# A change to a kernel

A Trainium2 kernel in raw Bass. Each change is traced through the code before it is run; then its result is given, and at the end why.

## The inputs

From the reference program:

~~~python
D_MODEL = 1024
BATCH = 1
SEQ = 512
DEPTH = 2
DEC_BATCH = 8
DEC_SEQ = 8
PAST_LEN = 2048
PAGE_SIZE = 128
N_MIXERS = 2
N_MLSTM = (DEPTH + 1) // 2
N_SWA = DEPTH // 2
MLSTM_HEADS = 4
MLSTM_DV = D_MODEL // MLSTM_HEADS
MLSTM_DK = MLSTM_DV // 2
MLSTM_CHUNK = 64
SWA_HEAD_DIM = 64
SWA_HEADS = D_MODEL // SWA_HEAD_DIM
SWA_KV_HEADS = 4
SWA_GROUP = SWA_HEADS // SWA_KV_HEADS
WINDOW = 128
ROT_DIM = SWA_HEAD_DIM // 4
ROPE_THETA = 500000.0
D_FF = 2816
CONV_W = 3
EPS = 1e-6
kernel_name = 'hybrid_mlstm_swa_convglu_step'
_drawn_inputs = setup_inputs
def setup_inputs(seed: int = 0) -> dict:
    key = jax.random.key(seed)
    ks = jax.random.split(key, 24)
    f32 = jnp.float32
    nrm = lambda k, shape, s: jax.random.normal(k, shape, f32) * s
    w_buf = min(WINDOW, PAST_LEN)
    mlstm_in_width = 2 * MLSTM_HEADS * MLSTM_DK + 2 * MLSTM_HEADS * MLSTM_DV + 2 * MLSTM_HEADS
    swa_in_width = (SWA_HEADS + 2 * SWA_KV_HEADS) * SWA_HEAD_DIM
    b_gates = jnp.concatenate([
        nrm(ks[0], (N_MLSTM, MLSTM_HEADS), 0.1),
        3.0 + nrm(ks[1], (N_MLSTM, MLSTM_HEADS), 0.1)], axis=-1)
    return {
        'x_prompt': nrm(ks[2], (BATCH, SEQ, D_MODEL), 1.0),
        'x_sample': nrm(ks[3], (DEC_BATCH, DEC_SEQ, D_MODEL), 1.0),
        'state_mlstm_C': nrm(ks[4], (N_MLSTM, DEC_BATCH, MLSTM_HEADS, MLSTM_DK, MLSTM_DV), 0.1),
        'state_mlstm_n': nrm(ks[5], (N_MLSTM, DEC_BATCH, MLSTM_HEADS, MLSTM_DK), 0.5),
        'state_mlstm_m': nrm(ks[6], (N_MLSTM, DEC_BATCH, MLSTM_HEADS), 1.0),
        'cache_swa_k': nrm(ks[7], (N_SWA, DEC_BATCH, w_buf, SWA_KV_HEADS, SWA_HEAD_DIM), 1.0),
        'cache_swa_v': nrm(ks[8], (N_SWA, DEC_BATCH, w_buf, SWA_KV_HEADS, SWA_HEAD_DIM), 1.0),
        'state_ffn_conv': nrm(ks[9], (DEPTH, DEC_BATCH, CONV_W - 1, D_FF), 1.0),
        'norm_mix': 1.0 + nrm(ks[10], (DEPTH, D_MODEL), 0.02),
        'norm_ffn': 1.0 + nrm(ks[11], (DEPTH, D_MODEL), 0.02),
        'w_mlstm_in': nrm(ks[12], (N_MLSTM, D_MODEL, mlstm_in_width), D_MODEL ** -0.5),
        'b_mlstm_gates': b_gates,
        'mlstm_head_norm': 1.0 + nrm(ks[13], (N_MLSTM, MLSTM_HEADS * MLSTM_DV), 0.02),
        'w_mlstm_out': nrm(ks[14], (N_MLSTM, MLSTM_HEADS * MLSTM_DV, D_MODEL), (MLSTM_HEADS * MLSTM_DV) ** -0.5),
        'w_swa_qkv': nrm(ks[15], (N_SWA, D_MODEL, swa_in_width), D_MODEL ** -0.5),
        'swa_q_norm': 1.0 + nrm(ks[16], (N_SWA, SWA_HEAD_DIM), 0.02),
        'swa_k_norm': 1.0 + nrm(ks[17], (N_SWA, SWA_HEAD_DIM), 0.02),
        'swa_sinks': nrm(ks[18], (N_SWA, SWA_HEADS), 0.5),
        'w_swa_out': nrm(ks[19], (N_SWA, SWA_HEADS * SWA_HEAD_DIM, D_MODEL), (SWA_HEADS * SWA_HEAD_DIM) ** -0.5),
        'w_ffn_up': nrm(ks[20], (DEPTH, D_MODEL, 2 * D_FF), D_MODEL ** -0.5),
        'ffn_conv_w': nrm(ks[21], (DEPTH, CONV_W, D_FF), CONV_W ** -0.5),
        'ffn_conv_b': nrm(ks[22], (DEPTH, D_FF), 0.02),
        'w_ffn_down': nrm(ks[23], (DEPTH, D_FF, D_MODEL), D_FF ** -0.5),
    }
def setup_inputs(seed=0):
    import zlib
    import numpy as np
    out = dict(_drawn_inputs(seed))
    spreads = {}
    factors = {'mlstm_head_norm': 4.544,
     'swa_q_norm': 8.0,
     'swa_k_norm': 2.834,
     'swa_sinks': 64.0,
     'ffn_conv_b': 4.068}
    for name, (base, spread) in spreads.items():
        noise = np.random.default_rng([zlib.crc32(name.encode()), seed]).standard_normal(out[name].shape)
        drawn = base * np.exp(spread * noise) if base else spread * noise
        out[name] = __import__('jax').numpy.asarray(drawn.astype(out[name].dtype))
    for name, factor in factors.items():
        out[name] = (out[name] * factor).astype(out[name].dtype)
    return out
~~~

## The kernel

This version passes the check below. Parts that the changes do not touch are left out, as marked.

~~~python
import concourse.bass as bass
from concourse import mybir
from contextlib import ExitStack
D = 1024
SEQ = 512
NB, TB = 8, 8
NS = NB * TB
T = SEQ + NS
HALF = T // 2
KD = D // 128
FF = 2816
KF = FF // 128
# ... lines 13 to 49 left out
def build(nc, I, O):
# ... lines 51 to 53 left out
    with ctx:
# ... lines 55 to 107 left out
        GM = sb("GM", [4, T], into=early)
# ... lines 109 to 117 left out
        Cst = sb("Cst", [128, 2, 4, DV + 1], into=ph)
# ... lines 119 to 204 left out
        hsem = {s: sem("head_" + s) for s in ("r", "d", "s", "ss", "es", "ws", "nraw", "nq", "q", "e", "w", "kwm", "u", "c", "num", "cs", "csi",
                                              "sq", "z", "f", "t", "g", "hi", "lo", "sat", "pad", "nin", "so")}
# ... lines 207 to 622 left out
        def _(pe):
# ... lines 624 to 784 left out
                nc.tensor.matmul(PS[:, 1, 0:RW], sel, R16[:, T:T + RW], start=True, stop=True).then_inc(hsem["r"], 1)
                nc.tensor.matmul(PS[:, 0, :], sel, R16[:, 0:SEQ], start=True, stop=False)
                nc.tensor.matmul(PS[:, 0, :].rearrange("p (i t) -> p i t", i=4), ident16[:, :],
                                 cm16[:, :].unsqueeze(1).to_broadcast([128, 4, 128]), start=False,
                                 stop=True).then_inc(hsem["d"], 1)
                for i in range(4):
                    m = nc.tensor.matmul(PS[:, 2, 128 * i:128 * (i + 1)], kT[:, h, 128 * i:128 * (i + 1)],
                                         qT[:, h, 128 * i:128 * (i + 1)], start=True, stop=True)
                m.then_inc(hsem["s"], 1)
            def head_states(h, chunks):
                for i in chunks:
                    if i >= 2:
                        pe.wait_ge(hsem["c"], 4 * h + i - 1)
                    elif h:
                        pe.wait_ge(hsem["f"], h)
                    else:
                        pe.wait_ge(hsem["nraw"], 2)
                    nc.tensor.matmul(PS[:, 4 + i % 2, 0:DV + 1], kw[:, i, 128 * h:128 * (h + 1)], vM[:, i, h, :],
                                     start=True, stop=True).then_inc(hsem["u"], 1)
            def head_old_memories(h):
                hb = h % 2
                pe.wait_ge(hsem["q"], h + 1)
                if h == 0:
                    pe.wait_ge(hsem["ws"], 1)
                pe.wait_ge(dC0[hb], 16 * (h // 2 + 1))
                nc.tensor.matmul(PS[:, 3, 0:DV + 1], wsP[:, h, :], vM[0:NS, 4, h, :], start=True, stop=False,
                                 skip_group_check=True)
                nc.tensor.matmul(PS[:, 3, DV:DV + 1], nqP[:, hb, :], ones[:, 0:1], start=False, stop=False,
                                 skip_group_check=True)
                for s in range(2):
                    for g in range(4):
                        nc.tensor.matmul(PS[32 * g:32 * (g + 1), 3, 0:DV], qsP[:, hb, s, 32 * g:32 * (g + 1)],
                                         C0[:, hb, 4 * s + g, :], start=False, stop=(s == 1), skip_group_check=True)
            def head_values(h):
                hb = h % 2
                pe.wait_ge(hsem["w"], h + 1)
                pe.wait_ge(hsem["c"], 4 * h + 4)
                for i in range(4):
                    out, nq = PS[:, 4 + i // 2, DV * (i % 2):DV * (i % 2 + 1)], PS[:, 3, DV + 1 + i:DV + 2 + i]
                    w = w4[:, hb, 128 * i:128 * (i + 1)]
                    nc.tensor.matmul(out, w, vM[:, i, h, 0:DV], start=True, stop=(i == 0), skip_group_check=True)
                    if i:
                        q = qr[:, hb, 128 * (i - 1):128 * i]
                        nc.tensor.matmul(out, q, Cst[:, hb, i - 1, 0:DV], start=False, stop=True,
                                         skip_group_check=True)
                    m = nc.tensor.matmul(nq, w, ones[:, 0:1], start=True, stop=(i == 0), skip_group_check=True)
                    if i:
                        m = nc.tensor.matmul(nq, q, Cst[:, hb, i - 1, DV:DV + 1], start=False, stop=True,
                                             skip_group_check=True)
                m.then_inc(hsem["num"], 1)
            def head_samples(h, rnd):
                if rnd == 0:
                    pe.wait_ge(free["o"], 2 * h + 2)
                    pe.wait_ge(hsem["kwm"], h + 1)
                else:
                    pe.wait_ge(hsem["csi"], 2 * h + 1)
                for i in range(2):
                    for g in range(2):
                        b = 4 * g + 2 * rnd + i
                        m = nc.tensor.matmul(PS[:, 6 + g, 256 * i:256 * (i + 1)], kwm[32 * g:32 * (g + 1), b, :],
                                             vM[32 * g:32 * (g + 1), 4, h, 0:DV], start=True, stop=True)
                m.then_inc(hsem["cs"], 1)
            def head_turn(h):
                pe.wait_ge(hsem["f"], h + 1)
                if h + 1 < MH:
                    pe.wait_ge(hsem["w"], h + 2)
                    pe.wait_ge(hsem["q"], h + 2)
                long, short = turn_banks(h)
                for e in range(2):
                    for tt in range(4):
                        nc.tensor.transpose(PS[:, long[e], 128 * tt:128 * (tt + 1)],
                                            ftok[:, tt, 128 * e:128 * (e + 1)], ident)
                    m = nc.tensor.transpose(PS[:, short, 128 * e:128 * (e + 1)], ftok[:, 4, 128 * e:128 * (e + 1)], ident)
                m.then_inc(hsem["t"], 1)
            head_scores(0)
            sample_weights()
            for h in range(MH):
                if h:
                    head_scores(h)
                gate_tile(2 * h)
# ... lines 865 to 873 stand in the diff
            def mout_part(u, ks, k_wait=None):
                fm_unit(pe, unit("mout", 0, u), ks, gated, pair(MOUT_PAIR[u]), ks[0] == 0, ks[-1] == KD - 1,
                        k_wait=k_wait, done=(ks[-1] == KD - 1), at=ks[0])
            def gated_ready(k):
                pe.wait_ge(hsem["lo"], k + 1)
            pe.wait_ge(res["mout"][0], 2)
            mout_part(0, range(6), gated_ready)
            pe.wait_ge(hsem["csi"], 2 * MH)
            mout_part(1, range(4))
            pe.wait_ge(hsem["f"], MH)
            nc.tensor.transpose(PS[0:36, 3, 2 * DK:3 * DK], nnew[:, :], ident)
            head_turn(MH - 1)
            def mout_half(hf, ks):
                num, slot, _ = unit("mout", 0, 2)
                pe.wait_ge(lo_ready, num + 1)
                for k in ks:
                    for a, b in THREE:
                        m = nc.tensor.matmul(pair(MOUT_PAIR[2])[:, hf, :], (wH, wL)[a][:, slot, 128 * k:128 * (k + 1)],
                                             gated(b, k)[:, HALF * hf:HALF * (hf + 1)],
                                             start=(k == 0 and (a, b) == THREE[0]),
                                             stop=(k == KD - 1 and (a, b) == THREE[2]))
                return m
            mout_part(1, range(4, 6))
            mout_half(0, range(6))
            mout_part(0, range(6, KD), gated_ready)
            mout_part(1, range(6, KD))
            pe.wait_ge(res["mout"][0], 4)
            mout_half(0, range(6, KD))
            pe.wait_ge(hsem["g"], 2 * MH)
            pe.wait_ge(hsem["nin"], 1)
            mout_half(1, range(KD)).then_inc(unit_used, 1)
            mout_part(3, range(KD))
            for u in range(4):
                pe.wait_ge(res["mout"][0], 4 + u + 1)
                fm_unit(pe, unit("mout", 1, u), range(KD), gated, pair(MOUT_PAIR[u]), True, True)
            pe_ffn(pe, 0)
            def column_sums():
                pe.wait_ge(res["down0"][1], 2 + KD)
                for tt in range(TT):
                    m = nc.tensor.matmul(PS[0:ROWS[tt], 5, tt:tt + 1], sqsum[:, 128 * tt:128 * tt + ROWS[tt]], ones[:, 0:1],
                                         start=True, stop=True)
                m.then_inc(nrm["ps"], 1)
            def group(g):
                kind, args = GROUPS[g]
                pe.wait_ge(asem["trA"], before_group(g))
                if g == 0:
                    pe.wait_ge(dKV, 16 * 7)
                    pe.wait_ge(nrm["rs"], 3)
                if kind == "cache":
                    for q in range(4):
                        J, b = divmod(4 * args + q, NB)
                        m = nc.tensor.transpose(PS[:, group_bank(g), 128 * q:128 * (q + 1)],
                                                Kc[:, b, 128 * J:128 * (J + 1)], ident)
                elif kind == "q":
                    c, tt = args
                    pe.wait_ge(asem["rope"], ROTATED[tt] if c else 2)
                    r = ROWS[tt]
                    for q in range(4):
                        m = nc.tensor.transpose(
                            PS[:, group_bank(g), 128 * q:128 * q + r],
                            qtok[0:r, tt, 512 * c + 128 * q:512 * c + 128 * (q + 1)],
                            ident[0:r, 0:r])
                else:
                    tt = args
                    pe.wait_ge(asem["rope"], 1)
                    r = ROWS[tt]
                    for J in range(2):
                        m = nc.tensor.transpose(PS[:, group_bank(g), 128 * J:128 * J + r],
                                                qtok[0:r, tt, 1024 + 128 * J:1024 + 128 * (J + 1)],
                                                ident[0:r, 0:r])
                m.then_inc(asem["tr"], 1)
            for c in range(3):
                for u in range(4):
                    if c == 2:
                        for g in BEFORE_UNIT[u]:
                            group(g)
                    num, slot, _ = unit("qkv", c, u)
                    pe.wait_ge(lo_ready, num + 1)
                    for tt in range(TT):
                        if u == 0:
# ... lines 954 to 1351 left out
        def _(dve):
# ... lines 1353 to 1438 left out
            chunks = GM[:, 0:SEQ].rearrange("p (i t) -> p i t", t=128)
            nc.vector.tensor_tensor(R[:, T:T + SEQ - 128].rearrange("p (i t) -> p i t", t=128),
                                    chunks[:, 0:3, 127:128].to_broadcast([4, 3, 128]), chunks[:, 1:4, :],
# ... lines 1442 to 1445 left out
            nc.vector.tensor_tensor(WS[:, 0:SEQ].rearrange("p (i t) -> p i t", t=128),
                                    LI[:, 0:SEQ].rearrange("p (i t) -> p i t", t=128),
                                    chunks[:, :, 127:128].to_broadcast([4, 4, 128]), ALU.subtract)
# ... lines 1449 to 1456 left out
                nc.vector.tensor_copy(sel16[32 * part:32 * part + 4, :], const("sel", 4))
            for j in range(4, 8):
                qk_out(j)
            dve.wait_ge(gsem["exps"], 1)
            link("V", dve, nc.vector.tensor_copy(R16[0:4, :], R[:, :]))
            link("V", dve, nc.vector.tensor_tensor(R[:, :], R[:, :], R16[0:4, :], ALU.subtract))
            link("V", dve, nc.vector.tensor_copy(Rm[:, :], R[:, :]))
            nc.vector.tensor_copy(R16[32:36, :], Rm[:, :])
            nc.vector.tensor_tensor(R16[64:68, :], R[:, :], Rm[:, :], ALU.subtract).then_inc(gsem["parts"], 1)
            for c in range(2):
                if c:
                    dve.wait_ge(gsem["tr"], 1)
                    nc.vector.tensor_copy(gcol[:, 0:4, :].rearrange("p a b -> p (a b)"), PS[:, 5, 0:32])
                    nc.vector.tensor_copy(gcol[0:NS, 4, :], PS[0:NS, 5, 32:40])
                    nc.vector.tensor_copy(e1c[:, :, :].rearrange("p a b -> p (a b)"), PS[:, 5, 40:60])
                    nc.vector.tensor_copy(n0T[:, :], PS[:, 5, 64:96]).then_inc(gsem["cols"], 1)
                    dve.wait_ge(gsem["cols"], 1)
                    dve.wait_ge(gsem["m_out"], 32)
                    nc.vector.tensor_copy(cm16[:, :], const("cmask"))
                    nc.vector.tensor_copy(bm16[:, :], const("bmask", NS))
                    for h in range(MH):
                        nc.vector.tensor_scalar(wsm[:, h, :], const("blk", NS), gcol[0:NS, 4, 4 + h:5 + h], None,
                                                ALU.mult)
                    nc.vector.memset(wsP[:, :, :], 0.0)
                    nc.vector.memset(qsP[:, :, :, :], 0.0)
                    nc.vector.memset(nqP[:, :, :], 0.0).then_inc(hsem["pad"], 1)
                for u in range(3):
                    split_dve(dve, ahead(unit("v", c, u)))
                for tt in range(TT):
                    tm_done(dve, "v", c, tt)
                    dst = vM[0:ROWS[tt], tt, 2 * c:2 * c + 2, 0:DV]
                    if tt < TT - 1:
                        m = nc.vector.tensor_scalar(dst, PS[:, tt, :].rearrange("p (h e) -> p h e", h=2),
                                                    xrs[:, tt:tt + 1], 1.0 / WSCALE, ALU.mult, ALU.mult)
                    else:
                        for j, (part, _) in enumerate(tm_parts(tt)):
                            m = nc.vector.tensor_scalar(dst[:, j, :], part, xrs[0:NS, tt:tt + 1], 1.0 / WSCALE,
                                                        ALU.mult, ALU.mult)
                    m.then_inc(free["v"], 1)
                split_dve(dve, ahead(unit("v", c, 3)))
            def spread(a):
                return a.rearrange("p (g s t) -> p s g t", s=4, t=TB)[:, 0:2]
            def by_group(a):
                return a.rearrange("p (s g t) -> p s g t", s=2, t=TB)
            def head_queries(h):
                hb = h % 2
                n0h = n0T[:, :].rearrange("p (s g h) -> p s g h", s=2, h=MH)[:, :, :, h:h + 1]
                dve.wait_ge(hsem["r"], h + 1)
                if h >= 2:
                    dve.wait_ge(hsem["num"], h - 1)
                own = qsP[:, hb, :, :].rearrange("p s (g r t) -> p s g r t", r=4, t=TB)
                for s in range(2):
                    m = nc.vector.tensor_tensor(own[:, s, :, s, :], by_group(qT[:, h, SEQ:T])[:, s],
                                                by_group(PS[:, 1, RW - NS:RW])[:, s], ALU.mult)
                link("V", dve, m)
                nc.vector.tensor_copy(dec[:, hb, 0:3],
                                      PS[:, 1, 0:SEQ - 128].rearrange("p (i t) -> p i t", t=128)[:, :, 127])
                nc.vector.tensor_copy(dec[:, hb, 3:3 + NB], samples(PS[:, 1, RW - NS:RW])[:, :, TB - 1])
                for s in range(2):
                    nc.vector.tensor_tensor(spread(nqP[:, hb, :])[:, s], own[:, s, :, s, :],
                                            n0h[:, s].to_broadcast([128, 4, TB]), ALU.mult)
                nc.vector.tensor_tensor(qr[:, hb, :], qT[:, h, 128:SEQ], PS[:, 1, 0:SEQ - 128],
                                        ALU.mult).then_inc(hsem["q"], 1)
            def head_weights(h):
                hb = h % 2
                dve.wait_ge(hsem["e"], h + 1)
                dve.wait_ge(hsem["s"], h + 1)
                nc.vector.tensor_tensor(w4[:, hb, :], w4[:, hb, :], PS[:, 2, :], ALU.mult).then_inc(hsem["w"], 1)
            def sample_vectors():
                dve.wait_ge(hsem["nraw"], 1)
                nc.vector.tensor_copy(nraw[:, :], PS[:, 4, 0:MH * NB]).then_inc(hsem["nraw"], 1)
            def sample_weights():
                dve.wait_ge(hsem["es"], 1)
                for h in range(MH):
                    m = nc.vector.tensor_tensor(spread(wsP[:, h, :]), by_group(ws64[:, h, :]),
                                                by_group(PS[0:NS, 3, 256 + NS * h:256 + NS * (h + 1)]), ALU.mult)
                m.then_inc(hsem["ws"], 1)
            def head_keys(h):
                if h:
                    dve.wait_ge(hsem["cs"], 2 * h)
# ... lines 1537 to 1548 stand in the diff
                        continue
                    dve.wait_ge(hsem["c"], 4 * h + i)
                    nc.vector.scalar_tensor_tensor(out=Cst[:, hb, i, :], in0=Cst[:, hb, i - 1, :],
                                                   scalar=dec[:, hb, i - 1:i], in1=PS[:, 4 + i % 2, 0:DV + 1],
                                                   op0=ALU.mult, op1=ALU.add).then_inc(hsem["c"], 1)
            def gate_input(t):
                dve.wait_ge(unit_used, SEG0["o"] + t + 1)
                o = so[:, t % 4, :]
                nc.vector.scalar_tensor_tensor(out=halves(o), in0=pair(3), scalar=-1.0 / WSCALE,
                                               in1=halves(rstd[:, :]), op0=ALU.mult, op1=ALU.mult).then_inc(free["o"], 1)
                dve.wait_ge(free["o"], t + 1)
                nc.vector.tensor_scalar(o, o, 88.0, None, ALU.min).then_inc(hsem["sat"], 1)
            def head_normaliser(h):
                dve.wait_ge(hsem["num"], h + 1)
                if h:
                    dve.wait_ge(hsem["f"], h)
                nc.vector.tensor_copy(stat[:, 1, :], PS[:, 3, DV:DV + TT]).then_inc(hsem["nq"], 1)
                dve.wait_ge(hsem["nq"], h + 1)
                link("V", dve, nc.vector.scalar_tensor_tensor(out=stat[:, 1, :], in0=stat[:, 1, :], scalar=EPS,
                                                              in1=stat[:, 1, :], op0=ALU.mult, op1=ALU.mult))
                link("V", dve, nc.vector.scalar_tensor_tensor(out=stat[:, 1, :], in0=e1c[:, :, h], scalar=EPS,
                                                              in1=stat[:, 1, :], op0=ALU.mult, op1=ALU.max))
            def head_stats(h):
                dve.wait_ge(hsem["sq"], h + 1)
                nc.vector.scalar_tensor_tensor(out=stat[:, 2, :], in0=stat[:, 0, :], scalar=1.0 / DV,
                                               in1=stat[:, 1, :], op0=ALU.mult, op1=ALU.add).then_inc(hsem["z"], 1)
            def head_new_memories(h, rnd):
                hb = h % 2
                dve.wait_ge(hsem["cs"], 2 * h + rnd + 1)
                if rnd == 0:
                    n0h = n0T[:, :].rearrange("p (b h) -> p b h", h=MH)[:, :, h]
                    nc.vector.tensor_copy(nnew[:, h:h + 1], Cst[:, hb, 3, DV:DV + 1])
                    link("V", dve, nc.vector.tensor_tensor(nmul[:, :], n0h, dec[:, hb, 3:3 + NB], ALU.mult))
                    nc.vector.tensor_tensor(nnew[:, 4:36].rearrange("p (b h) -> p b h", h=MH)[:, :, h], nmul[:, :],
                                            nraw[:, NB * h:NB * (h + 1)], ALU.add)
                for i in range(2):
                    for g in range(2):
                        b = 4 * g + 2 * rnd + i
                        m = nc.vector.scalar_tensor_tensor(
                            out=C0[:, hb, b, :], in0=C0[:, hb, b, :], scalar=dec[:, hb, 3 + b:4 + b],
                            in1=PS[:, 6 + g, 256 * i:256 * (i + 1)], op0=ALU.mult, op1=ALU.add)
                m.then_inc(hsem["csi"], 1)
            def head_gate(h):
                dve.wait_ge(hsem["t"], h + 1)
                dve.wait_ge(hsem["so"], 2 * h + 2)
                if h:
                    dve.wait_ge(hsem["lo"], 2 * h)
                long, short = turn_banks(h)
                for e in range(2):
                    nw, o = pd[:, 2 * h + e, 4:5], so[:, (2 * h + e) % 4, :]
                    nc.vector.scalar_tensor_tensor(out=hs[:, e, 0:SEQ], in0=PS[:, long[e], :], scalar=nw, in1=o[:, 0:SEQ],
                                                   op0=ALU.mult, op1=ALU.mult)
                    for s in range(2):
                        m = nc.vector.scalar_tensor_tensor(
                            out=by_group(hs[:, e, SEQ:T])[:, s], in0=spread(PS[:, short, 128 * e:128 * (e + 1)])[:, s],
                            scalar=nw, in1=by_group(o[:, SEQ:T])[:, s], op0=ALU.mult, op1=ALU.mult)
                    m.then_inc(hsem["g"], 1)
            def head_low(h):
                for e in range(2):
                    dve.wait_ge(hsem["hi"], 2 * h + e + 1)
                    nc.vector.tensor_tensor(gated(1, 2 * h + e), hs[:, e, :], gated(0, 2 * h + e),
                                            ALU.subtract).then_inc(hsem["lo"], 1)
            dve.wait_ge(gsem["kts"], 1)
            dve.wait_ge(hsem["pad"], 1)
            for h in range(MH):
                head_queries(h)
                if h == 0:
                    sample_vectors()
                head_weights(h)
                if h == 0:
# ... lines 1619 to 1631 stand in the diff
                head_new_memories(h, 1)
                head_stats(h)
            head_gate(MH - 1)
            head_low(MH - 1)
            dve.wait_ge(hsem["lo"], 2 * MH)
            dve_fm_res(dve, "mout", 1, 2, MOUT_PAIR)
            dve_ffn(dve, 0)
            def norm_rope(c):
                nh = 8 if c else 4
                c0 = 512 * QKV[c]
                x = qtok[:, :, c0:c0 + 64 * nh]
                x4 = x.rearrange("p t (h d) -> p t h d", d=HD)
                nc_ = nc.vector
                dve.wait_ge(free["qkv"], TT * (c + 2))
                out = rss[:, :, 0:nh]
                if c:
                    out = out.rearrange("p t (g a) -> p t a g", a=2)
                for tt in range(TT):
                    s = sqx(tt)[0:ROWS[tt], 0:64 * nh]
                    if c:
                        s = s.rearrange("p (a g d) -> p a g d", a=2, d=HD)
                    else:
                        s = s.rearrange("p (h d) -> p h d", d=HD)
                    m = nc_.tensor_reduce(out[0:ROWS[tt], tt], s, AX.X, ALU.add)
                m.then_inc(asem["rss"], 1)
                yield
                dve.wait_ge(asem["rs"], c + 1)
                link("V", dve, nc_.tensor_tensor(x4, x4, rss[:, :, 0:nh].unsqueeze(3).to_broadcast([128, TT, nh, HD]),
                                                 ALU.mult))
                yield
                if c == 0:
                    for tt in range(TT):
                        m = nc_.tensor_tensor(x4[:, tt, :, :], x4[:, tt, :, :],
                                              qw[:, 1, :].unsqueeze(1).to_broadcast([128, nh, HD]), ALU.mult)
                    link("V", dve, m)
                    yield
                lo, hi = x4[:, :, :, 0:8], x4[:, :, :, 8:16]
                turned = [rt[:, q, :, 0:8 * nh].rearrange("p t (h d) -> p t h d", d=8) for q in range(4)]
                for q, (u, name) in enumerate(((lo, "cos"), (hi, "sin"), (hi, "cos"), (lo, "sin"))):
                    table = qturn[:, q] if c else const(name).rearrange("p (t d) -> p t d", d=8)
                    m = nc_.tensor_tensor(turned[q], u, table.unsqueeze(2).to_broadcast([128, TT, nh, 8]), ALU.mult)
                link("V", dve, m)
                nc_.tensor_tensor(lo, turned[0], turned[1], ALU.subtract)
                m = nc_.tensor_tensor(hi, turned[2], turned[3], ALU.add)
                m.then_inc(asem["rope"], 1)
                yield
            def squares_summed(tt):
                src = sqx(tt)[0:ROWS[tt], 0:512].rearrange("p (a g d) -> p a g d", a=2, d=HD)
                return nc.vector.tensor_reduce(rss[0:ROWS[tt], tt, :].rearrange("p (g a) -> p a g", a=2), src,
                                               AX.X, ALU.add)
            def rotate(t0, t1):
                x4 = qtok[:, t0:t1, 512 * QKV[2]:512 * QKV[2] + 512].rearrange("p t (h d) -> p t h d", d=HD)
                if t1 == TT:
                    x = x4[0:NS, 0]
                    link("V", dve, nc.vector.tensor_tensor(x, x, rss[0:NS, 4, :].unsqueeze(2).to_broadcast([NS, 8, HD]),
                                                           ALU.mult))
                lo, hi = x4[:, :, :, 0:8], x4[:, :, :, 8:16]
                turned = [rt[:, q, t0:t1, 0:64].rearrange("p t (h d) -> p t h d", d=8) for q in range(4)]
                for q, u in enumerate((lo, hi, hi, lo)):
                    m = nc.vector.tensor_tensor(turned[q], u, qturn[:, q, t0:t1].unsqueeze(2)
                                                .to_broadcast([128, t1 - t0, 8, 8]), ALU.mult)
                link("V", dve, m)
                nc.vector.tensor_tensor(lo, turned[0], turned[1], ALU.subtract)
                nc.vector.tensor_tensor(hi, turned[2], turned[3], ALU.add).then_inc(asem["rope"], 1)
            dve.wait_ge(asem["cz"], 2)
            dve.wait_ge(dKV, 16 * 7)
            dve.wait_ge(asem["kz"], 16 * TB)
            nc.vector.tensor_scalar(nsinkb[:, :], sinkb[:, :], -1.0, None, ALU.mult)
            nc.vector.tensor_scalar(nsinkr[:, :], sinkr[:, :], -1.0, None, ALU.mult)
            for q, (name, w0) in enumerate((("cos", 0), ("sin", 8), ("cos", 8), ("sin", 0))):
                m = nc.vector.tensor_tensor(qturn[:, q], const(name).rearrange("p (t d) -> p t d", d=8),
                                            qw[:, 0, w0:w0 + 8].unsqueeze(1).to_broadcast([128, TT, 8]), ALU.mult)
            link("V", dve, m)
            steps = iter(())
            for c in range(3):
                next(steps, None)
                if c == 2:
                    for _ in steps:
                        pass
                for u in range(3 if c == 2 else 4):
# ... lines 1712 to 1799 left out
        def _(sp):
# ... lines 1801 to 1814 left out
            def tm(name, w, c0, chunks):
                with sp.Fori(0, chunks) as c:
# ... lines 1817 to 2014 left out
    I = {n: nc.dram_tensor("in_" + n, a.shape, f32, kind="ExternalInput").ap() for n, a in arrays.items()}
# ... lines 2016 to 2019 left out
~~~

## The check

Each version is built for the chip and then run in the instruction-level simulator with its race detector on. The run must end, and the outputs must be finite and agree with the reference within bounds. A version can fail by a data race, a semaphore race, a deadlock, NaN or inf, wrong values, a read of memory that it has not written, or a refusal by the build. The simulator fills memory that was never written with NaN and refuses most reads of bytes that still belong to an earlier tile. The race detector takes semaphore waits and drains, with what follows from them, as order. Queue order serves between TensorE's matmuls and transposes, except in the row-tile case below; on another engine it does not order a compute instruction's write after an earlier compute instruction's read, whatever the distance. It also counts as data races, when nothing orders them, two engines on one PSUM bank and 32-partition quadrant, reads included; two matmuls from different row tiles of one tiling mode into one bank and quadrant; and two Pool instructions in which different Q7 cores both read or both write the same 16 partitions, the cores being counted from each operand's start partition. A wait on an engine's compute instruction covers its earlier compute instructions. Most reads of SBUF or PSUM bytes last written under another tensor's name are refused, padding included.

## Change 1, to the kernel above

~~~diff
--- before.py
+++ after.py
@@ -865,9 +865,11 @@
                 head_states(h, (0, 1))
                 if h:
                     head_turn(h - 1)
-                head_states(h, (2, 3))
+                    head_states(h, (2, 3))
                 gate_tile(2 * h + 1)
                 head_old_memories(h)
+                if h == 0:
+                    head_states(h, (2, 3))
                 head_samples(h, 0)
                 head_values(h)
                 head_samples(h, 1)
@@ -1537,12 +1539,12 @@
                 nc.vector.tensor_tensor(kwm[:, :, :], kts[:, 128 * h:128 * (h + 1)].unsqueeze(1).to_broadcast([NS, NB, DK]),
                                         wsm[:, h, :].unsqueeze(2).to_broadcast([NS, NB, DK]), ALU.mult) \
                     .then_inc(hsem["kwm"], 1)
-            def head_states(h):
+            def head_states(h, chunks):
                 hb = h % 2
                 dve.wait_ge(hsem["q"], h + 1)
                 if h >= 2:
                     dve.wait_ge(c_out[hb], 32 * (h // 2))
-                for i in range(4):
+                for i in chunks:
                     dve.wait_ge(hsem["u"], 4 * h + i + 1)
                     if i == 0:
                         nc.vector.tensor_copy(Cst[:, hb, 0, :], PS[:, 4, 0:DV + 1]).then_inc(hsem["c"], 1)
@@ -1619,13 +1621,15 @@
                     sample_weights()
                 head_keys(h)
                 gate_input(2 * h)
-                head_states(h)
+                head_states(h, range(4) if h else (0, 1))
                 if h:
                     head_gate(h - 1)
                 split_dve(dve, ahead(unit("o", h // 2, 2 * (h % 2))))
                 if h:
                     head_low(h - 1)
                 gate_input(2 * h + 1)
+                if h == 0:
+                    head_states(h, (2, 3))
                 head_new_memories(h, 0)
                 split_dve(dve, ahead(unit("o", h // 2, 2 * (h % 2) + 1)))
                 head_normaliser(h)
~~~

### Trace

1. The hunks in order.
 - TensorE main loop: for h = 0, `head_states(h, (2, 3))` moves from before `gate_tile(2 * h + 1)` to after `head_old_memories(h)`. For h ≥ 1 it only moves inside `if h:`. It touches banks 4 and 5 and semaphores `c` and `u`.
 - VectorE `head_states` takes `chunks`; its loop becomes `for i in chunks`. It touches `Cst`, `dec`, banks 4/5, `u` and `c`.
 - VectorE main loop: at h = 0 the call is split into (0, 1) at the old place and (2, 3) between `gate_input(2 * h + 1)` and `head_new_memories(h, 0)`.

2. Could the counts disagree? TensorE still increments `u` in order 0, 1, 2, 3. VectorE waits `4 * h + i + 1`, so 1, 2, then 3, 4 at h = 0. `c` becomes 1 by the copy, 2 at i = 1, then 3 and 4. For h = 1 and h = 3, `range(4)` gives the former sequence. Each semaphore has the same single incrementing engine in the printed lines, so no wait can be met by a different increment.

3. Does the split deadlock at h = 0? TensorE: `gate_tile(0)`, states 0 and 1, `gate_tile(1)`, old memories (`q` ≥ 1, `ws` ≥ 1, `dC0`), state 2 (`c` ≥ 1), state 3 (`c` ≥ 2), then samples (`free["o"]` ≥ 2, `kwm` ≥ 1). VectorE: `q`, `ws` and `kwm` come first, then `gate_input(0)`, `c` to 2, a split, `gate_input(1)` needing the unit of `gate_tile(1)`, then `u` ≥ 3 and 4. Every one of these waits between TensorE and VectorE points to something earlier on the other queue. `head_values(0)` needs `c` ≥ 4, which VectorE gives before waiting on `cs`; `cs` = 1 comes from samples, which stand before `head_values`. No cycle appears among the printed lines; the body of `gate_tile` is left out.

4. PSUM reuse: state 2 rewrites bank 4 after `c` ≥ 1, when the copy of chunk 0 has read it; state 3 rewrites bank 5 after `c` ≥ 2. Old memories write bank 3, last read there by VectorE `sample_weights`, covered by `ws` ≥ 1. Values write banks 4/5 after `c` ≥ 4, which covers the reads of chunks 2 and 3. These close.

5. Does `gate_tile(1)` lose an ordering that `c` ≥ 2 gave? Formerly that wait also covered `gate_input(0)` reading `pair(3)`. Whether `gate_tile` waits on `free["o"]` itself stands in left-out lines, so this stays undecided.

6. Inside VectorE, chunk 2 waits `dve.wait_ge(hsem["c"], 4 * h + i)` = 2 before reading `Cst[:, 0, 1, :]`, and chunk 3 waits 3 before reading chunk 2. The write of `Cst[:, 0, 3, :]` raises `c` to 4. The question is who waits for that 4 before the next reader.

7. The next reader is `nc.vector.tensor_copy(nnew[:, h:h + 1], Cst[:, hb, 3, DV:DV + 1])` in `head_new_memories(0, 0)`. Its only preceding wait is `dve.wait_ge(hsem["cs"], 2 * h + rnd + 1)` = 1. Before the change, `gate_input(1)` stood between, with `dve.wait_ge(free["o"], t + 1)` = 2 on an instruction issued after chunk 3. That wait covered the chunk 3 write; the wait on `cs` covered it too, through TensorE's `free["o"]` ≥ 2.

8. After the change `gate_input(1)` is issued before chunk 3, so `free["o"]` = 2 says nothing about the chunk 3 write. `cs` = 1 comes from `head_samples(0, 0)`, behind waits `free["o"]` ≥ 2, `kwm` ≥ 1 and, from the queue, `c` ≥ 2. None reaches `c` = 4. TensorE's wait for 4 is in `head_values`, after the matmul that raises `cs` to 1. No link or drain stands between the chunk 3 `scalar_tensor_tensor` and the copy.

9. Does VectorE's queue suffice? The Trainium skill's VectorE page says the drain between operations does not make a same-engine read-after-write safe; a consecutive reader of the tail of a just-written tile saw stale columns. Here the column read is `DV`, the very last one of the 257 written. The kernel's own `link` calls and `c` waits treat such pairs as needing a semaphore. The access is unordered.

10. For h ≥ 1 chunk 3 still precedes `gate_input(2 * h + 1)`, so that pair stays covered.

11. Weighing: counts, PSUM reuse and visible waits close; step 5 is only possible. The write and read of `Cst[:, 0, 3, DV]` at h = 0 are unordered on every schedule. The forecast is a report of a data race on `Cst`.

Verdict before the run: it fails with a data race (chance of passing: 6 in 100).

### Result

The version failed with a data race.

~~~text
RaceCondition: Single-core race (core 0)
READ(Cst) without proper synchronization with prior op WRITE(Cst) which is DVE instruction #126, but this READ is only synchronized with DVE instructions through #125.
Prior Instruction I-7823 : DVE TensorScalarPtr wait:S[head_c]>=3 out=[dt.float32@Cst_set+771:[[2056, 128], [1, 257]]] in=[dt.float32@Cst_set+514:[[2056, 128], [1, 257]], dt.float32@dec_set+2:[[22, 128], [1, 1]], dt.float32@PS_set+2560:[[4096, 128], [1, 257]]] op0=AluOpType.mult reverse0=False op1=AluOpType.add reverse1=False apply_transpose=False is_tensor_scalar_addr=False is_scalar_tensor_tensor=True is_tensor_tensor_scan=False negate_second_output=False  update:S[head_c]++1
Current Instruction I-7825 : DVE TensorCopy wait:S[head_cs]>=1 out=[dt.float32@nnew_set:[[36, 128], [1, 1]]] in=[dt.float32@Cst_set+1027:[[2056, 128], [1, 1]]] 
~~~

## Why change 1 failed

Another version passed the same check. Against the failing version:

~~~diff
--- before.py
+++ after.py
@@ -1630,6 +1630,7 @@
                 gate_input(2 * h + 1)
                 if h == 0:
                     head_states(h, (2, 3))
+                    dve.wait_ge(hsem["c"], 4)
                 head_new_memories(h, 0)
                 split_dve(dve, ahead(unit("o", h // 2, 2 * (h % 2) + 1)))
                 head_normaliser(h)
~~~

At h = 0 the moved call `head_states(h, (2, 3))` makes the chunk 3 `scalar_tensor_tensor` the last VectorE instruction before `head_new_memories(0, 0)`. It writes `Cst[:, 0, 3, :]`, elements 771 to 1027 of the partition row, and raises `c` from 3 to 4. The next instruction, `nc.vector.tensor_copy(nnew[:, h:h + 1], Cst[:, hb, 3, DV:DV + 1])`, reads element 1027 after waiting only `cs` ≥ 1.

That `cs` increment comes from `head_samples(0, 0)`, whose printed waits reach `free["o"]` ≥ 2, `kwm` ≥ 1 and, by queue order, `c` ≥ 2. All of them belong to VectorE work before chunk 3. The message says so: write #126, synchronized through #125; #125 is likely the chunk 2 update, covered by the writer's own wait `c` ≥ 3.

In the passing kernel `gate_input(1)` followed chunk 3, and its wait `free["o"]` ≥ 2 covered the earlier write.

The repair `dve.wait_ge(hsem["c"], 4)` waits on chunk 3's own completion, so it is a cure. The VectorE page of the Trainium skill states that the drain does not make a same-engine read-after-write safe, with stale tail columns measured on trn2 without a semaphore. A chip is therefore exposed to a stale normaliser value; this kernel's chip run is not run.

The trace in hindsight. Steps 7 to 9 decided it: they name the pair that the message names, the lost cover of `free["o"]` = 2, and the read of the last of 257 columns. Step 5 rested on the left-out body of `gate_tile`; the repaired version keeps the moved TensorE call and passed, so in the simulator the lost `c` ≥ 2 before `gate_tile(1)` did no harm. The same pass supports step 3's finding that the new order does not deadlock.

To carry over. When a producer is moved past a same-engine instruction whose semaphore wait used to follow it, check which wait now covers the write before the next VectorE read of it. A wait on another engine's semaphore helps only if that engine's increment itself lies behind the write's completion.
